# A change to a kernel

A Trainium2 kernel in Tile. Each change is traced through the code before it is run; then its result is given, and at the end why.

## The inputs

From the reference program:

~~~python
D_MODEL = 1024
BATCH = 1
SEQ = 512
DEPTH = 2
CHUNK = 64
Q_BLOCK = 128
EPS = 1e-6
NEG_INF = -1e30
MLA_HEADS = 8
QK_NOPE = 64
QK_ROPE = 32
V_HEAD = 64
Q_LORA = 256
KV_LORA = 128
ROPE_THETA = 10000.0
MLA_WIDTH = MLA_HEADS * V_HEAD
POOL_WINDOWS = (2, 4, 8, 16)
POOL_GROUPS = 4
POOL_GROUP_DIM = 64
POOL_WIDTH = POOL_GROUPS * POOL_GROUP_DIM
POOL_MAX_WIN = 16
SGU_BLOCK = 128
SGU_GROUPS = 4
SGU_GROUP_DIM = 64
SGU_WIDTH = SGU_GROUPS * SGU_GROUP_DIM
CONV_K = 3
CONV_WIDTH = 256
N_BRANCH = 4
D_FF = ((8 * D_MODEL + 3 * 256 - 1) // (3 * 256)) * 256
IN_SIZES = (Q_LORA, KV_LORA, QK_ROPE, POOL_WIDTH, SGU_WIDTH, SGU_WIDTH,
            CONV_WIDTH, CONV_WIDTH, CONV_WIDTH, N_BRANCH * D_MODEL)
IN_WIDTH = sum(IN_SIZES)
N_A = DEPTH // 2
N_B = DEPTH - N_A
LEFT_CHUNKS = 8
BAND = (LEFT_CHUNKS + 1) * CHUNK
PAD = LEFT_CHUNKS * CHUNK
D_RNN = D_MODEL
LRU_BLOCKS = 8
LRU_BW = D_RNN // LRU_BLOCKS
CONV_W = 4
LRU_C = 8.0
N_HEADS = 16
HEAD_DIM = D_MODEL // N_HEADS
def setup_inputs(seed=0):
    out = dict(first_inputs(seed))
    for name, value in second_inputs(seed + 1).items():
        if name != "x":
            out[name + "_2"] = value
    return out
def setup_inputs(seed=0):
    import zlib
    import numpy as np
    out = dict(_drawn_inputs(seed))
    spreads = {}
    factors = {'g_cq': 6.738,
     'g_ckv': 4.102,
     'a_norm_2': 4.298,
     'a_conv_b_2': 3.94,
     'a_b_gate_2': 8.0,
     'kv_norm_2': 8.0,
     'k_norm_2': 8.0,
     'b_norm_2': 8.0,
     'b_q_norm_2': 8.0,
     'b_rel_bias_2': 8.0}
    for name, (base, spread) in spreads.items():
        noise = np.random.default_rng([zlib.crc32(name.encode()), seed]).standard_normal(out[name].shape)
        drawn = base * np.exp(spread * noise) if base else spread * noise
        out[name] = __import__('jax').numpy.asarray(drawn.astype(out[name].dtype))
    for name, factor in factors.items():
        out[name] = (out[name] * factor).astype(out[name].dtype)
    return out
~~~

## The kernel

This version passes the check below. Parts that the changes do not touch are left out, as marked.

~~~python
import math
from contextlib import ExitStack
import numpy as np
import concourse.bass as bass
import concourse.tile as tile
from concourse import mybir
F32 = mybir.dt.float32
F32R = mybir.dt.float32r
I32 = mybir.dt.int32
AF = mybir.ActivationFunctionType
ALU = mybir.AluOpType
AX = mybir.AxisListType.X
PSUM = bass.MemoryType.PSUM
P = 128
T = 512
D = 1024
KT = 8
EPS = 1e-6
NEG = -1e30
NHID1 = 22
NHID2 = 32
ALL, H0, H1, ALLP = slice(0, 512), slice(0, 256), slice(256, 512), slice(0, P)
H64 = slice(0, 64), slice(64, P)
_COLS = {}
def _layout(where, names):
    o = 0
    for name, n in names:
        _COLS[name] = (where, o, n)
        o += n
    return o
NPRM = _layout(
# ... lines 32 to 45 left out
NTAB = _layout(1, [("ident", 128), ("dup", 128), ("rope", 512), ("inv16", 32)])
WIDE = {"wide": ("mm", "mm", "mm", "s", "s", "o"), "rec": ("mm", "mm", "mm", "o", "t", "t")}
class Norm:
    pass
class Net:
    def __init__(self, ctx, tc, d, out):
        self.tc, self.nc, self.d, self.out = tc, tc.nc, d, out
        self.base = ctx.enter_context(tc.tile_pool(name="base", bufs=1))
        self.psum = ctx.enter_context(tc.tile_pool(name="psum", bufs=1, space=PSUM))
        self.prm = self.base.tile([P, NPRM], F32, name="prm")
        self.tab = self.base.tile([P, NTAB], F32, name="tab")
        self.uid = 0
        self.wide = 0
        self.after = []
    def name(self, s):
        self.uid += 1
        return f"{s}_{self.uid}"
    def c(self, name, a=0, b=None):
        where, o, n = _COLS[name]
        return (self.tab if where else self.prm)[:, o + a:o + (n if b is None else b)]
    def ps(self, tag, shape=(P, T)):
        if tag in WIDE:
            tag = WIDE[tag][self.wide % 6]
            self.wide += 1
        bufs = {"mm": 3, "s": 2, "o": 1, "t": 2}[tag]
        return self.psum.tile(list(shape), F32, tag=tag, bufs=bufs, name=self.name("ps_" + tag))
    def t(self, pool, tag, bufs, shape=(P, T), dt=F32):
        return pool.tile(list(shape), dt, tag=tag, bufs=bufs, name=self.name(tag))
    def pair(self, pool, tag, bufs, shape=(P, T)):
        return self.t(pool, tag + "h", bufs, shape, F32R), self.t(pool, tag + "l", bufs, shape, F32R)
    def split(self, hl, src, scale=None, eng=None):
        nc = self.nc
        h, l = hl
        if scale is None:
            a = nc.scalar.activation(out=h, in_=src, func=AF.Copy)
            b = (eng or nc.vector).tensor_tensor(out=l, in0=src, in1=h.bitcast(F32), op=ALU.subtract)
        else:
            a = nc.scalar.activation(out=h, in_=src, func=AF.Copy, scale=scale)
            b = nc.vector.scalar_tensor_tensor(out=l, in0=src, scalar=scale, in1=h.bitcast(F32),
                                               op0=ALU.mult, op1=ALU.subtract)
        return a, b
    def split_values(self, v, src, eng=None):
        src = src.rearrange("p (j h c) -> p j h c", j=2, h=2)
        self.split((v[:, :, 0::3], v[:, :, 1:3]), src, eng=eng)
    def load(self, src, n, gains=None, pool=None, tag="", cap=1024, raw_bufs=3, bufs=3, fix=None, raw=None, pool_cols=0):
        pool = pool or self.base
        raw = self.t(*((raw or ("raw" + tag, pool))[::-1]), raw_bufs, (P, 1024 if raw else cap))
        h, l = self.pair(pool, "w" + tag, bufs, (P, cap))
        self.nc.sync.dma_start(out=raw[:, :n], in_=src)
        if fix is not None:
            fix(raw)
        with ExitStack() as st:
            if self.after:
                for ins in self.after.pop():
                    st.enter_context(self.tc.issue_after(ins.ins))
            if gains is not None:
                k = gains.shape[-1]
                v = raw[:, :n].rearrange("p (k c) -> p k c", k=k)
                self.nc.gpsimd.tensor_tensor(out=v, in0=v, in1=gains[:, :, None].to_broadcast([P, k, n // k]),
                                             op=ALU.mult)
            if pool_cols:
                self.nc.scalar.activation(out=h[:, :n], in_=raw[:, :n], func=AF.Copy)
                for a, b, eng in ((0, n - pool_cols, self.nc.vector), (n - pool_cols, n, self.nc.gpsimd)):
                    if a < b:
                        eng.tensor_tensor(out=l[:, a:b], in0=raw[:, a:b], in1=h[:, a:b].bitcast(F32), op=ALU.subtract)
            else:
                self.split((h[:, :n], l[:, :n]), raw[:, :n])
        return h[:, :n], l[:, :n]
    def mm3(self, ps, a, b, first, last):
        mm = self.nc.tensor.matmul
        mm(out=ps, lhsT=a[0], rhs=b[0], start=first, stop=False)
        mm(out=ps, lhsT=a[0], rhs=b[1], start=False, stop=False)
        mm(out=ps, lhsT=a[1], rhs=b[0], start=False, stop=last)
    def gemm(self, ws, xs, tag="wide", halves=False, pss=None, behind=()):
        pss = pss or [self.ps(tag) for _ in ws]
        n = len(xs)
        for cs in (H0, H1) if halves else (ALL,):
            for k in range(n):
                s = slice(k * P, (k + 1) * P)
                with ExitStack() as st:
                    for a, ins in behind:
                        if ins is not None and k >= a:
                            st.enter_context(self.tc.issue_after(ins.ins))
                    for ps, (h, l) in zip(pss, ws):
                        x = (xs[k][0][:, cs], xs[k][1][:, cs]) if halves else xs[k]
                        self.mm3(ps[:, cs] if halves else ps, (h[:, s], l[:, s]), x, k == 0, k == n - 1)
        return pss
    def gemm_steps(self, w, xs, tag):
        ps = self.ps(tag)
        for k, x in enumerate(xs):
            s = slice(k * P, (k + 1) * P)
            self.mm3(ps, (w[0][:, s], w[1][:, s]), x, k == 0, k == len(xs) - 1)
            yield
        return ps
# ... lines 140 to 152 left out
    def stats(self, r, S, n, cs):
        nc = self.nc
        i0, i1 = cs.start // P, cs.stop // P
        ps = self.ps("t")
        for i in range(i0, i1):
            self.summed = nc.tensor.matmul(out=ps[:, i:i + 1], lhsT=S[:, i * P:(i + 1) * P],
                                           rhs=self.c("ones", 0, 1), start=True, stop=True)
        self.rsqrt(r[:, i0:i1], ps[:, i0:i1], i1 - i0, 1.0 / n)
        return self.spread(r, range(i0, i1))[:, cs]
    def spread(self, r, tiles):
        ps = self.ps("t")
        for i in tiles:
            self.turned = self.nc.tensor.transpose(out=ps[:, i * P:(i + 1) * P],
                                                   in_=r[:, i:i + 1].to_broadcast([P, P]), identity=self.c("ident"))
        return ps
    def square_into(self, S, src, first, eng=None):
        nc = self.nc
        if first:
            nc.scalar.activation(out=S, in_=src, func=AF.Square)
        else:
            q = self.t(self.base, "sq", 2)[:, :S.shape[-1]]
            nc.scalar.activation(out=q, in_=src, func=AF.Square)
            (eng or nc.gpsimd).tensor_tensor(out=S, in0=S, in1=q, op=ALU.add)
    def norm_begin(self, g):
        n = Norm()
        n.g, n.xs = g, [None] * KT
        n.S = self.t(self.base, "S", 2)
        n.r = self.t(self.base, "r", 2, (P, 4))
        n.rb = self.t(self.base, "rb", 2)
        return n
    def norm_split(self, n, k, cs):
        if n.xs[k] is None:
            n.xs[k] = self.pair(self.base, "x", KT)
        h, l = n.xs[k]
        x = self.x[k][:, cs]
        return self.split((h[:, cs], l[:, cs]), x, n.g[:, k:k + 1] if n.g is not None else None)
    def norm_step(self, n, k, cs):
        self.norm_split(n, k, cs)
        self.square_into(n.S[:, cs], self.x[k][:, cs], k == 0)
    def norm_end(self, n, cs):
        self.nc.scalar.activation(out=n.rb[:, cs], in_=self.stats(n.r, n.S, D, cs), func=AF.Copy)
    def update(self, fs, rb, n, cs):
        nc = self.nc
        for k in range(KT):
            f, x = fs[k][:, cs], self.x[k][:, cs]
            nc.vector.tensor_tensor(out=f, in0=f, in1=rb, op=ALU.mult)
            nc.gpsimd.tensor_tensor(out=x, in0=x, in1=f, op=ALU.add)
            last = self.norm_split(n, k, cs)
        return last
    def scores(self, it, qb):
        nc = self.nc
        w = (qb + 1) * P
        s = self.ps("s")
        qs = slice(qb * P, w)
        q, k, rows = it["q"], it["k"], it["rows"]
        self.mm3(s[:, :w], (q[0][rows, qs], q[1][rows, qs]), (k[0][rows, :w], k[1][rows, :w]), True, True)
        bias = it.get("bias")
        if bias is None:
            nc.vector.memset(s[0:64, w - 64:w], NEG)
        else:
            pass
        m = self.t(self.base, "mx", 6, (P, 1))
        p = self.t(it["pool"], "p", it.get("p", 3))
        sm = self.t(self.base, "sm", 6, (P, 1))
        if bias is None:
            nc.vector.reduce_max(out=m, in_=s[:, :w], axis=AX, negate=True)
            nc.scalar.activation(out=p[:, :w], in_=s[:, :w], func=AF.Exp, bias=m, accum_out=sm)
        else:
            nc.vector.tensor_tensor_reduce(out=p[:, :w], in0=s[:, :w], in1=bias[:, 512 - w:], scale=-1.0,
                                           scalar=3e38, op0=ALU.add, op1=ALU.min, accum_out=m)
            nc.scalar.activation(out=p[:, :w], in_=p[:, :w], func=AF.Exp, bias=m, scale=-1.0, accum_out=sm)
        nc.vector.reciprocal(out=sm, in_=sm)
        if qb == 3:
            nc.scalar.activation(out=p, in_=p, func=AF.Copy, scale=sm)
        else:
            nc.vector.tensor_scalar(out=p[:, :w], in0=p[:, :w], scalar1=sm, scalar2=None, op0=ALU.mult)
        return p
    def turn(self, it, qb, p):
        nc = self.nc
        if qb == 0:
            it["pt"] = self.pair(it["pool"], "pt", 1, (P, 13, P))
        pth, ptl = it["pt"]
        pt = self.ps("t")
        for kb in range(qb + 1):
            ks = slice(kb * P, (kb + 1) * P)
            self.mark = nc.tensor.transpose(out=pt[:, ks], in_=p[:, ks], identity=self.c("ident"))
        dst = slice(qb, qb + 3 * qb + 1, 3)
        src = pt[:, :(qb + 1) * P].rearrange("p (k c) -> p k c", c=P)
        self.split((pth[:, dst], ptl[:, dst]), src)
        if qb == 3:
            o = self.ps("o")
            for kb in range(4):
                bs = slice(4 * kb, 4 * kb + 4 - kb)
                for pt in (pth, ptl):
                    nc.tensor.matmul(out=o[:, kb * P:], lhsT=it["v"](kb), rhs=pt[:, bs],
                                     start=kb == 0 and pt is pth, stop=kb == 3 and pt is ptl)
            a, b = (slice(0, 64), slice(64, 128))[::it["step"]]
            f = self.t(it["pool"], "of", it.get("of", 1))
            nc.scalar.activation(out=f[a], in_=o[b], func=AF.Copy)
            it["done"](o[a], f[a], a)
    def heads(self, items, filler, held=99):
        pend = []
        def turn():
            self.turn(*pend.pop(0))
        steps = iter(range(99))
        def fill():
            with self.tc.issue_after(self.mark.ins) if next(steps) >= held else ExitStack():
                next(filler, None)
        items[0]["prep"](items[0])
        for n, it in enumerate(items):
            for qb in range(4):
                pend.append((it, qb, self.scores(it, qb)))
                fill()
                if len(pend) > 2:
                    turn()
                if qb == 1 and n + 1 < len(items):
                    items[n + 1]["prep"](items[n + 1])
                fill()
        while pend:
            fill()
            turn()
            fill()
        for _ in filler:
            pass
    def mix(self, l, gnext):
        nc, tc, d = self.nc, self.tc, self.d
        V, S_, G = nc.vector, nc.scalar, nc.gpsimd
        N = self.norm
        xs, r, rb = N.xs, N.r, N.rb
        keep = ExitStack()
        mp = keep.enter_context(tc.tile_pool(name=f"mix{l}", bufs=1, reuse_waits="tile"))
        aout = [self.t(mp, "aout", 4) for _ in range(4)]
        outs = {}
        chunk = lambda i: self.load(d["w_in"][l, i], 1024, pool_cols=1024 if 6 <= i < 16 else 0)
        keep_hp = ExitStack()
        with tc.tile_pool(name=f"att{l}", bufs=1, reuse_waits="tile") as ap:
            wide = lambda: self.t(ap, "tt", 5, (P, 528))
            tmp = lambda: wide()[:, :T]
            f2 = [tmp(), tmp(), tmp(), tmp()]
            Sq, Sk = self.t(self.base, "S", 2), self.t(self.base, "S", 2)
# ... lines 293 to 295 left out
            V.tensor_tensor(out=f2[2], in0=self.first[2], in1=rb, op=ALU.mult)
            self.square_into(Sk, f2[2], True)
            pk = self.gemm(self.ahead, xs, "mm")[0]
            V.tensor_tensor(out=f2[3], in0=pk, in1=rb, op=ALU.mult)
            G.tensor_tensor(out=f2[3], in0=f2[3], in1=self.c("rope"), op=ALU.mult)
            pv = [self.ps("s", (P, 2, 256)) for _ in range(2)]
            for c in range(2):
                wh, wl = chunk(4 + c)
                for k in range(4):
                    x = xs[c * 4 + k]
                    ws = slice(k * 256, (k + 1) * 256)
                    for i in range(4):
                        ts = slice(i * P, (i + 1) * P)
                        self.mm3(pv[i // 2][:, i % 2], (x[0][:, ts], x[1][:, ts]), (wh[:, ws], wl[:, ws]),
                                 c == k == i % 2 == 0, c == 1 and k == 3 and i % 2 == 1)
            rl = self.t(self.base, "r8", 1, (P, 8))
            ps = self.ps("t")
            for j, S in enumerate((Sq, Sk)):
                for i in range(4):
                    nc.tensor.matmul(out=ps[:, 4 * j + i:4 * j + i + 1], lhsT=S[:, i * P:(i + 1) * P],
                                     rhs=self.c("inv", j, j + 1), start=True, stop=True)
            self.rsqrt(rl, ps[:, :8], 8, 1.0)
            pq, pl = self.spread(rl, range(4)), self.spread(rl[:, 4:], range(4))
            turned = self.turned.ins
            cq = [self.pair(ap, "cq", 2) for _ in range(2)]
            ckv, kr = self.pair(ap, "ckv", 1), self.pair(ap, "kr", 1)
            for k in range(2):
                V.tensor_tensor(out=f2[k], in0=pq, in1=f2[k], op=ALU.mult)
# ... lines 324 to 330 left out
            hp = keep_hp.enter_context(tc.tile_pool(name=f"heads{l}", bufs=1, reuse_waits="tile"))
            keys = [self.pair(hp, f"k{n}", 1) for n in range(3)]
            for rows, k in ((H64[1], keys[0]), (H64[0], keys[1])):
                self.split((k[0][rows], k[1][rows]), pr[rows], scale=96 ** -0.5)
            for a, b in zip(keys[2], keys[1]):
                G.tensor_copy(out=a[H64[0]], in_=b[H64[0]])
            rope = self.t(hp, "rope", 1)
            nc.sync.dma_start(out=rope, in_=d["rope"])
            ss = self.t(hp, "ss", 1, (P, 4))
            vv = [self.t(hp, "p", 3) for _ in range(2)]
            for i in range(4):
                f = vv[i // 2][:, i % 2 * 256:i % 2 * 256 + 256]
                S_.activation(out=f, in_=pv[i // 2][:, i % 2], func=AF.Copy, scale=r[:, i:i + 1])
                sq = self.t(self.base, "sq", 2)[:, :256]
                S_.activation(out=sq, in_=f, func=AF.Square, accum_out=ss[:, i:i + 1])
            r2 = self.t(hp, "rv", 1, (P, 4))
            self.rsqrt(r2, ss, 4, 1.0 / 256)
            vn = [v.rearrange("p c q -> p (c q)") for v in self.pair(hp, "pt", 1, (P, 13, P))]
            for i in range(4):
                s = slice(i * 256, (i + 1) * 256)
                self.split((vn[0][:, s], vn[1][:, s]), vv[i // 2][:, i % 2 * 256:i % 2 * 256 + 256],
                           scale=r2[:, i:i + 1])
            def blank(raw):
                G.memset(raw[64:128, :512].rearrange("p (g i) -> p g i", i=P)[:, :, 0:64], 0.0)
            bb = self.t(hp, "p", 3)[:, :256]
            nc.sync.dma_start(out=bb, in_=d["sgu_b"][l])
            us = []
            for j in (6, 7):
                w = chunk(j)
                with tc.issue_after(turned) if j == 7 else ExitStack():
                    ps = self.gemm([w], xs, "mm")[0]
                us.append(tmp())
                V.tensor_tensor(out=us[-1], in0=ps, in1=rb, op=ALU.mult)
            def gating():
                wh, wl = self.load(d["sgu_w"][l], 512, fix=blank)
                for ct in range(2):
                    f = self.t(mp, f"c{ct}", 1)
                    ws = slice(ct * 256, (ct + 1) * 256)
                    for half in range(2):
                        ps = self.ps("s", (P, 2, 2, P))
                        for n in range(2):
                            cs = slice((half * 2 + n) * 256 + ct * P, (half * 2 + n) * 256 + ct * P + P)
                            self.mm3(ps[:, n], (vn[0][:, cs], vn[1][:, cs]), (wh[:, ws], wl[:, ws]), True, True)
                        for g in range(2):
                            rows = slice(g * 64, g * 64 + 64)
                            V.scalar_tensor_tensor(
                                out=f[rows, half * 256:half * 256 + 256].rearrange("p (n i) -> p n i", i=P),
                                in0=ps[rows, :, g], scalar=self.c(f"g_sgu_v{l}", ct, ct + 1)[rows],
                                in1=bb[rows, None, ct * P:ct * P + P].to_broadcast([64, 2, P]), op0=ALU.mult,
                                op1=ALU.add)
                    G.tensor_tensor(out=f, in0=f, in1=us[ct], op=ALU.mult)
                    outs[f"c{ct}"] = f
            val = [None]
            def values(grp):
                wv = self.load(d["w_v"][l, grp], 256, pool=hp, tag="q", cap=384, raw_bufs=1, bufs=2)
                val[0] = self.t(ap, "v", 1, (P, 4, 2, 4, 64), F32R)
                for i in range(0, 4, 2):
                    ps = self.ps("mm", (P, 2, 256))
                    for n in range(2):
                        ts = slice((i + n) * P, (i + n + 1) * P)
                        self.mm3(ps[:, n], (ckv[0][:, ts], ckv[1][:, ts]), wv, True, True)
                    for n in range(2):
                        self.split_values(val[0][:, i + n], ps[:, n])
            def prep(it):
                j, odd = divmod(it["hd"], 2)
                w = d["w_qk"][l, j]
                wh, wl = self.load(w[:, 384:] if odd else w[:, :384], 256 if odd else 384, pool=hp, tag="q", cap=384,
                                   raw_bufs=1, bufs=2)
                ps = self.ps("mm")
                for k in range(2):
                    s = slice(k * P, (k + 1) * P)
                    self.mm3(ps, (wh[:, s], wl[:, s]), cq[k], k == 0, k == 1)
                it["q"] = self.pair(hp, "q", 2)
                f = self.t(hp, "of", 1)
                V.tensor_tensor(out=f, in0=ps, in1=rope if odd else self.c("rope"), op=ALU.mult)
                self.split(it["q"], f)
                it["k"] = keys[odd * (1 + j % 2)]
                if not odd:
                    ps = self.ps("mm")
                    self.mm3(ps, (wh[:, 256:], wl[:, 256:]), ckv, True, True)
                    for rows, k in zip(H64, (keys[0], keys[1 + j % 2])):
                        self.split((k[0][rows], k[1][rows]), ps[rows], scale=96 ** -0.5)
            def item(hd):
                j = hd // 2
                def done(o, f, rows):
                    V.tensor_tensor(out=aout[j][rows], in0=o, in1=f, op=ALU.add)
                    if hd == 3:
                        values(1)
                return dict(hd=hd, step=1 - hd % 2 * 2, rows=ALLP, pool=hp, prep=prep, done=done,
                            v=lambda kb: val[0][:, kb, j % 2, hd % 2 * 2:hd % 2 * 2 + 2])
            def branches():
                pp, pc = [], []
                for ct in range(2):
                    pp = yield from self.gemm_steps(chunk(8 + ct), xs, "mm")
                    z = wide()
                    G.memset(z[:, 0:16], 0.0)
                    V.tensor_tensor(out=z[:, 16:], in0=pp, in1=rb, op=ALU.mult)
                    s, pooled, fin = wide(), wide(), wide()
                    acc = z
                    for step in range(2 + 2 * ct):
                        sh = 1 << step
                        nxt = s if step % 2 == 0 else pooled
                        lo = 2 * sh - 1
                        rows = slice(64, P) if step == 1 + 2 * ct else ALLP
                        G.tensor_tensor(out=nxt[rows, lo:], in0=acc[rows, lo:], in1=acc[rows, lo - sh:528 - sh],
                                        op=ALU.add)
                        prev, acc = acc, nxt
                    for rows, a in ((slice(0, 64), prev), (slice(64, P), acc)):
                        V.tensor_scalar(out=fin[rows, :T], in0=a[rows, 16:],
                                        scalar1=self.c("invw", ct, ct + 1)[rows], scalar2=None, op0=ALU.mult)
                        V.tensor_tensor(out=fin[rows, :16], in0=a[rows, 16:32],
                                        in1=self.c("inv16", ct * 16, ct * 16 + 16)[rows], op=ALU.mult)
                    V.tensor_tensor(out=fin[:, :T], in0=fin[:, :T], in1=z[:, 16:], op=ALU.subtract)
                    hl = (self.t(ap, "tt", 5, (P, 528), F32R)[:, :T], self.t(ap, "tt", 5, (P, 528), F32R)[:, :T])
                    self.split(hl, fin[:, :T])
                    w = self.load(d["pool_w"][l, :, ct * P:(ct + 1) * P], P, pool=hp, tag="q", cap=384, raw_bufs=1, bufs=2)
                    ps = self.ps("mm")
                    self.mm3(ps, w, hl, True, True)
                    f = self.t(mp, f"b{ct}", 1)
                    S_.activation(out=f, in_=ps, func=AF.Copy, scale=self.c(f"pool_scale{l}", ct, ct + 1))
                    outs[f"b{ct}"] = f
                for ct in range(2):
                    a, z, y = tmp(), wide(), tmp()
                    f = self.t(mp, f"d{ct}", 1)
                    G.memset(z[:, 0:2], 0.0)
                    for n, dst in ((0, a), (1, z[:, 2:514]), (2, f)):
                        ps = yield from self.gemm_steps(chunk(10 + 3 * ct + n), xs, "mm")
                        V.tensor_tensor(out=dst, in0=ps, in1=rb, op=ALU.mult)
                    G.tensor_tensor(out=z[:, 2:514], in0=z[:, 2:514], in1=a, op=ALU.mult)
                    cw = lambda k: self.c(f"conv_w{l}", k * 2 + ct, k * 2 + ct + 1)
                    S_.activation(out=y, in_=z[:, 0:512], func=AF.Copy, scale=cw(0))
                    for k in (1, 2):
                        V.scalar_tensor_tensor(out=y, in0=z[:, k:k + 512], scalar=cw(k), in1=y, op0=ALU.mult,
                                               op1=ALU.add)
                    G.tensor_tensor(out=f, in0=f, in1=y, op=ALU.mult)
                    outs[f"d{ct}"] = f
            values(0)
            items = [item(hd) for hd in range(8)]
            prep(items[0])
            items[0]["prep"] = lambda it: None
            gating()
            self.heads(items, branches())
            keep_hp.close()
        with tc.tile_pool(name=f"gate{l}", bufs=1, reuse_waits="tile") as gp:
            early = [self.gemm([chunk(16 + n)], xs, "mm")[0] for n in range(3)]
            br = {}
            for nm, fs in (("c", [outs["c0"], outs["c1"]]), ("b", [outs["b0"], outs["b1"]]),
                           ("d", [outs["d0"], outs["d1"]]), ("a", aout)):
                br[nm] = []
                for j, f in enumerate(fs):
                    if j % 2 == 0:
                        both = self.pair(gp, "wf", 5, (P, 2, T))
                    hl = (both[0][:, j % 2], both[1][:, j % 2])
                    self.split(hl, f)
                    br[nm].append(hl)
            ms = []
            for i in range(KT):
                m = self.t(gp, "m", 2)
                wo = None
                for n, nm in enumerate("cbda"):
                    ps = early.pop(0) if early else self.gemm([chunk(16 + i * 4 + n)], xs)[0]
                    g = self.t(gp, "g", 2)
                    V.tensor_tensor(out=g, in0=ps, in1=rb, op=ALU.mult)
                    S_.activation(out=g, in_=g, func=AF.Tanh, scale=0.5)
                    if nm == "a":
                        w = self.load(d["w_br"][l, i, :, 768:], 512)
                    else:
                        wo = wo or self.load(d["w_br"][l, i, :, :768], 768)
                        w = (wo[0][:, n * 256:n * 256 + 256], wo[1][:, n * 256:n * 256 + 256])
                    ps = self.gemm([w], br[nm])[0]
                    if n == 0:
                        V.scalar_tensor_tensor(out=m, in0=g, scalar=1.0, in1=ps, op0=ALU.add, op1=ALU.mult)
                    else:
                        V.scalar_tensor_tensor(out=g, in0=g, scalar=1.0, in1=ps, op0=ALU.add, op1=ALU.mult)
                        G.tensor_tensor(out=m, in0=m, in1=g, op=ALU.add)
                hl = self.pair(gp, "m_", 8)
                self.split(hl, m, scale=0.5)
                ms.append(hl)
            fs = [self.t(mp, tag, 4 if tag == "aout" else 1) for tag in ["aout"] * 4 + ["b0", "b1", "c0", "c1"]]
            def evac(S, i, ps, cs):
                S_.activation(out=fs[i][:, cs], in_=ps, func=AF.Copy, scale=self.c(f"g_post_mix{l}", i, i + 1))
                self.square_into(S[:, cs], ps, i == 0, V)
            self.closing(gp, 5, lambda i, **kw: self.load(d["w_out"][l, i], 1024, **kw), ms, evac, fs, gnext)
        keep.close()
    def closing(self, pool, nf, chunk, xs, evac, fs, gnext):
        nc, tc = self.nc, self.tc
        S = self.t(self.base, "S", 2)
        self.wide = 0
        for i in range(KT - 4):
            evac(S, i, self.gemm([chunk(i)], xs)[0], ALL)
        own = dict(pool=pool, tag="f", bufs=nf, raw=("raw", self.base))
        ws = [chunk(KT - 4, **own)] + [chunk(i) for i in range(KT - 3, KT)]
        first = [self.load(src, 1024, **own) for src in gnext[1][:3]]
        n = self.norm_begin(gnext[0])
        r = self.t(self.base, "r2", 2, (P, 4))
        for cs in (H0, H1):
            half = [(a[:, cs], b[:, cs]) for a, b in xs]
            for j, w in enumerate(ws):
                behind = [(0, self.summed if j else None), (0, self.turned if j == 3 else None)] if cs is H1 else []
                ps = self.gemm([w], half, pss=[self.ps("wide", (P, 256))], behind=behind)[0]
                evac(S, KT - 4 + j, ps, cs)
            nc.scalar.activation(out=n.rb[:, cs], in_=self.stats(r, S, D, cs), func=AF.Copy)
        for cs in (H0, H1):
            last = self.update(fs, n.rb[:, cs], n, cs)
        self.after = [last]
# ... lines 536 to 541 left out
        self.after = [(self.rooted,)] * 9 + [last] * 2
        self.norm = n
    def ffn(self, l, gnext):
        nc, tc, d = self.nc, self.tc, self.d
        V, S_, G = nc.vector, nc.scalar, nc.gpsimd
        xs, rb = self.norm.xs, self.norm.rb
        with tc.tile_pool(name=f"ffn{l}", bufs=1, reuse_waits="tile") as fp:
# ... lines 549 to 577 left out
            def evac(S, i, ps, cs):
                f = fs[i][:, cs]
                V.tensor_tensor(out=f, in0=ps, in1=f, op=ALU.add)
                self.square_into(S[:, cs], f, i == 0, V)
                S_.activation(out=f, in_=f, func=AF.Copy, scale=self.c(f"g_post_ffn{l}", i, i + 1))
            self.closing(fp, 4, chunk, hid, evac, fs, gnext)
    def recurrent(self, gnext):
        nc, tc, d = self.nc, self.tc, self.d
        V, S_, G = nc.vector, nc.scalar, nc.gpsimd
        xs, rb = self.norm.xs, self.norm.rb
        with tc.tile_pool(name="rec", bufs=1, reuse_waits="tile") as rp:
# ... lines 589 to 611 left out
            A, B, U = [], [], []
            Q = [self.t(rp, "Q", 2, (P, 4, T)) for _ in range(2)]
            def gates(h):
                return self.load(d["a_w_gate"][h], 1024, pool=rp, tag="g", bufs=1, raw=("raw", self.base))
            def lru(i, ps):
# ... lines 617 to 627 left out
                return wg, y, hl
            def post(i, wg, y, hl):
                pg = []
                for half in range(2):
# ... lines 632 to 650 left out
            def gelu(i, ps):
                u = self.t(rp, "y3", 4)
                w = self.t(rp, "U", 9)
                V.tensor_tensor(out=u, in0=ps, in1=rb, op=ALU.mult)
                S_.activation(out=w, in_=u, func=AF.Square)
                V.scalar_tensor_tensor(out=w, in0=w, scalar=1.0 / 0.044715, in1=u, op0=ALU.add, op1=ALU.mult)
                S_.activation(out=w, in_=w, func=AF.Tanh, scale=math.sqrt(2.0 / math.pi) * 0.044715)
                V.scalar_tensor_tensor(out=w, in0=w, scalar=1.0, in1=u, op0=ALU.add, op1=ALU.mult)
                U.append(w)
            def state(i):
                e1, e2 = G if i < 4 else (V, V, G, V)[i - 4], G if i < 4 else (G, G, V, V)[i - 4]
                e1.tensor_tensor(out=B[i], in0=B[i], in1=Q[i // 4][:, i % 4], op=ALU.mult)
                V.tensor_tensor_scan(out=B[i], data0=A[i], data1=B[i], initial=0.0, op0=ALU.mult, op1=ALU.add)
                e2.tensor_tensor(out=U[i], in0=U[i], in1=B[i], op=ALU.mult)
                hl = (self.t(rp, "U", 9, dt=F32R), self.t(rp, "A", 8, dt=F32R))
                self.split(hl, U[i], scale=0.5)
                gs.append(hl)
# ... lines 668 to 670 left out
            def fetch():
                if order:
                    ahead.append(self.load(d["a_w_in"][order.pop(0)], 1024, pool_cols=1024))
            def one():
                fetch()
                return self.gemm([ahead.pop(0)], xs, "rec")[0]
# ... lines 677 to 715 left out
    def mlp(self, l, gnext=None):
        nc, tc, d = self.nc, self.tc, self.d
        V, S_, G = nc.vector, nc.scalar, nc.gpsimd
        xs, rb = self.norm.xs, self.norm.rb
        with tc.tile_pool(name=f"mlp{l}", bufs=1, reuse_waits="tile") as fp:
# ... lines 721 to 750 left out
    def attention(self, gnext):
        nc, tc, d = self.nc, self.tc, self.d
        V, S_, G = nc.vector, nc.scalar, nc.gpsimd
        xs, r = self.norm.xs, self.norm.r
        with tc.tile_pool(name="att", bufs=1, reuse_waits="tile") as ap:
            gqk = self.t(ap, "gqk", 1, (P, 1))
            V.scalar_tensor_tensor(out=gqk, in0=self.c("q_norm"), scalar=0.125, in1=self.c("k_norm"),
                                   op0=ALU.mult, op1=ALU.mult)
            def project(which, qt, tag):
                g = self.c("b_norm" if which == 2 else "kv_norm")
                pss = [self.ps(tag, (P, 2, 256)) for _ in range(2)]
# ... lines 762 to 772 left out
                return pss
            def headed(which, qt, res):
                pss = yield from project(which, qt, "s" if which == 2 and qt == 0 else "mm")
                st = self.t(ap, "st", 2, (P, 4, 4))
# ... lines 777 to 794 left out
                for j in range(2):
# ... lines 796 to 803 left out
                    res.append(hl)
            def values(qt, res):
                pss = yield from project(1, qt, "mm")
                val = self.t(ap, "v", 2, (P, 4, 2, 4, 64), F32R)
                for i in range(4):
                    if i % 2 == 0:
                        f = self.t(ap, "qr", 3, (P, 2, 4, 64)).rearrange("p n h c -> p n (h c)")
                    S_.activation(out=f[:, i % 2], in_=pss[i // 2][:, i % 2], func=AF.Copy, scale=r[:, i:i + 1])
                    self.split_values(val[:, i], f[:, i % 2])
                res.append(val)
            def quarter(qt, res):
                k, q, v = [], [], []
                yield from headed(0, qt, k)
                yield from headed(2, qt, q)
                res.extend((k, q, v))
                if qt < 3:
                    yield from values(qt, v)
            os_ = [None] * 8
            bias = [self.t(ap, f"bias{n}", 1) for n in range(2)]
            for b in bias:
                G.memset(b[:, :256], 0.0)
            def out(k0, nk, c0, n=None):
                per = 8 // nk
                for i in range(KT):
                    if i % per == 0:
                        w = self.load(d["w_o"][c0 + i // per], 1024)
                    s = slice((i % per) * nk * P, (i % per + 1) * nk * P)
                    ps = yield from self.gemm_steps((w[0][:, s], w[1][:, s]), os_[k0:k0 + nk], "mm")
                    V.tensor_tensor(out=self.x[i], in0=ps, in1=self.x[i], op=ALU.add)
                    if n is not None:
                        self.norm_step(n, i, ALL)
# ... lines 835 to 837 left out
            for qt in range(4):
                nxt = []
                k, q, val = cur
                items = []
                for hh in range(4):
                    hd = qt * 4 + hh
                    def prep(it, hd=hd):
                        b = bias[hd % 2]
                        nc.sync.dma_start(out=b[:, 256:], in_=d["bias"][hd])
                        G.tensor_scalar(out=b[:, 256:], in0=b[:, 256:], scalar1=b[:, 256:257], scalar2=None,
                                        op0=ALU.subtract)
                        G.memset(b[0:64, 448:], NEG)
                        it["bias"] = b
                    def done(o, f, rows, hd=hd):
                        j = hd // 2
                        if hd % 2 == 0:
                            os_[j] = self.pair(ap, "o", 6) if j < 6 else self.pair(ap, "k", 4)
                        V.tensor_tensor(out=f, in0=o, in1=f, op=ALU.add)
                        self.split((os_[j][0][rows], os_[j][1][rows]), f, eng=G)
                    items.append(dict(p=4, step=1 - hh % 2 * 2, q=q[hh // 2], k=k[hh // 2], rows=slice((hh % 2) * 64, (hh % 2) * 64 + 64),
                                      pool=ap, prep=prep, done=done,
                                      v=lambda kb, hh=hh, val=val: val[0][:, kb, hh // 2, hh % 2 * 2:hh % 2 * 2 + 2]))
                def filler():
                    if qt < 3:
                        yield from quarter(qt + 1, nxt)
                    else:
                        yield from values(3, val)
                        yield from out(0, 4, 0)
                        yield from out(4, 2, 4)
                self.heads(items, filler(), 20 if qt == 3 else 99)
                cur = nxt
            n = self.norm_begin(gnext[0])
            for _ in out(6, 2, 6, n):
                pass
            self.norm_end(n, ALL)
            self.norm = n
    def run(self, stages=None):
        nc, d = self.nc, self.d
        self.x = [self.t(self.base, "xf", KT) for _ in range(KT)]
        nc.sync.dma_start(out=self.prm, in_=d["prm"])
        gs = lambda n, l="": self.c(f"{n}{l}")
        wi, gu, ai = d["w_in"], d["w_gu"], d["a_w_in"]
        todo = [
            (lambda g: self.mix(0, g), gs("g_pre_mix", 0), [wi[0, i] for i in range(4)]),
            (lambda g: self.ffn(0, g), gs("g_pre_ffn", 0), [gu[0, i % 2, i // 2] for i in range(4)]),
            (lambda g: self.mix(1, g), gs("g_pre_mix", 1), [wi[1, i] for i in range(4)]),
            (lambda g: self.ffn(1, g), gs("g_pre_ffn", 1), [gu[1, i % 2, i // 2] for i in range(4)]),
            (self.recurrent, gs("a_norm"), [ai[8], ai[9], ai[10], ai[11]], "mm"),
            (lambda g: self.mlp(0, g), gs("mlp_norm", 0), []),
            (self.attention, None, []),
            (lambda g: self.mlp(1, g), gs("mlp_norm", 1), []),
        ]
        stages = list(range(8)) if stages is None else stages
        first = []
        self.norm = self.norm_begin(todo[stages[0]][1])
        for k in range(KT):
            if k < len(todo[stages[0]][2]):
                first.append(self.load(todo[stages[0]][2][k], 1024))
            nc.sync.dma_start(out=self.x[k], in_=d["x"][k])
            self.norm_step(self.norm, k, ALL)
        nc.sync.dma_start(out=self.tab, in_=d["tab"])
        self.dup = self.base.tile([P, P], F32R, name="dup")
        nc.scalar.activation(out=self.dup, in_=self.c("dup"), func=AF.Copy)
        self.norm_end(self.norm, ALL)
        if first:
            self.first, self.ahead = self.gemm(first[:3], self.norm.xs), first[3:]
        for a, b in zip(stages, stages[1:] + [None]):
            if b is None and a != 7:
                b = 7
            todo[a][0](todo[b][1:] if b is not None else None)
# ... lines 908 to 910 left out
def build(tc, d, out, stages=None):
    with ExitStack() as ctx:
        Net(ctx, tc, d, out).run(stages)
def _fm(w):
    k, n = w.shape
    return w.reshape(k // P, P, n // P, P).transpose(2, 1, 0, 3).reshape(n // P, P, k)
def _pv(v):
    return v.reshape(-1, P).T
def _rope():
    inv = np.float32(10000.0) ** (-np.arange(0, 32, 2, dtype=np.float32) / np.float32(32))
    ang = np.arange(T, dtype=np.float32)[:, None] * inv[None, :]
    cos, sin = np.cos(ang).T, np.sin(ang).T
    return np.concatenate([np.ones((64, T)), cos, cos, -sin, sin]).astype(np.float32)
def arrange(inp):
    f = {k: np.asarray(v) for k, v in inp.items()}
    cst = np.zeros((P, NPRM), np.float32), np.zeros((P, NTAB), np.float32)
    def put(name, a):
        where, o, n = _COLS[name]
        cst[where][:, o:o + n] = a
# ... lines 930 to 942 left out
    for l in range(2):
        for n in ("g_pre_mix", "g_cq", "g_ckv", "pool_scale", "g_sgu_v", "g_post_mix", "g_pre_ffn", "g_post_ffn"):
            put(f"{n}{l}", _pv(f[n][l]))
        put(f"conv_w{l}", _pv(f["conv_w"][l].reshape(-1)))
        put(f"mlp_norm{l}", _pv(f["mlp_norm_2"][l]))
    for n in ("a_norm", "a_conv_w", "a_conv_b", "a_lambda", "kv_norm", "b_norm"):
        put(n, _pv(f[n + "_2"].reshape(-1)))
    bg = f["a_b_gate_2"][0].reshape(8, 2, P)
    put("a_b_gate", bg.transpose(2, 1, 0).reshape(P, 16))
    put("q_norm", np.tile(f["b_q_norm_2"][0], 2)[:, None])
    put("k_norm", np.tile(f["k_norm_2"], 2)[:, None])
    a = {"prm": cst[0], "tab": cst[1], "rope": np.roll(_rope(), 64, axis=0), "x": np.ascontiguousarray(f["x"][0].T).reshape(KT, P, T)}
    w = f["w_in"]
    o = np.cumsum([0, 256, 128, 32, 256, 256, 256, 256, 256, 256, 4096])
    col = lambda l, j: w[l][:, o[j]:o[j + 1]]
    w_in, w_qk, w_v, w_br = [], [], [], []
    for l in range(2):
        kr = col(l, 2)
        z = np.zeros((D, 64), np.float32)
        sv = col(l, 5).reshape(2, 4, P, 256).transpose(0, 2, 1, 3).reshape(2, P, 1024)
        cb, cc, cx = (_fm(col(l, j)) for j in (6, 7, 8))
        gates = _fm(col(l, 9)).reshape(4, 8, P, 1024)[[2, 1, 3, 0]].transpose(1, 0, 2, 3).reshape(32, P, 1024)
        w_in.append(np.concatenate([
            _fm(col(l, 0)), _fm(col(l, 1)), _fm(np.concatenate([z, kr, kr[:, 16:], kr[:, :16]], axis=1)), sv,
            _fm(col(l, 4)), _fm(col(l, 3)),
            np.stack([cc[0], cx[0], cb[0], cc[1], cx[1], cb[1]]), gates]))
        uq = f["w_uq"][l].reshape(256, 8, 96)
        uq = np.concatenate([uq, uq[:, :, 80:96], uq[:, :, 64:80]], axis=2)
        ukv = f["w_ukv"][l].reshape(P, 8, P)
        uq[:, 1::2] = np.roll(uq[:, 1::2], 64, axis=2)
        uq = uq.reshape(2, P, 4, 2, P).transpose(2, 3, 1, 0, 4).reshape(4, 2, P, 256)
        uk = ukv[:, :, :64].reshape(P, 4, P).transpose(1, 0, 2)
        w_qk.append(np.concatenate([uq[:, 0], uk, uq[:, 1]], axis=2))
        w_v.append(ukv[:, :, 64:].reshape(P, 2, 256).transpose(1, 0, 2))
        w_br.append(np.concatenate([_fm(f["w_br_" + n][l]) for n in "cbda"], axis=2))
    a["w_in"], a["w_qk"], a["w_v"], a["w_br"] = (np.stack(v) for v in (w_in, w_qk, w_v, w_br))
    a["sgu_w"] = f["sgu_w"].transpose(0, 3, 1, 2).reshape(2, P, 512)
    a["sgu_b"] = np.repeat(f["sgu_b"].reshape(2, 2, 2, P).transpose(0, 2, 1, 3), 64, axis=1).reshape(2, P, 256)
    pw = np.zeros((2, P, 2, P), np.float32)
    for g in range(4):
        s = slice((g % 2) * 64, (g % 2) * 64 + 64)
        pw[:, s, g // 2, s] = f["pool_w"][:, g]
    a["pool_w"] = pw.reshape(2, P, 256)
    a["w_out"] = np.stack([_fm(f["w_out"][l]) for l in range(2)])
    a["w_gu"] = np.stack([np.stack([_fm(f["w_ffn_gate"][l]), _fm(f["w_ffn_up"][l])]) for l in range(2)])
    a["w_down"] = np.stack([_fm(f["w_ffn_down"][l]) for l in range(2)])
    a["a_w_in"] = _fm(f["a_w_in_2"][0])
    a["a_w_gate"] = f["a_w_gate_2"][0].reshape(2, 4, P, 256).transpose(0, 2, 1, 3).reshape(2, P, 1024)
    a["a_w_out"] = _fm(f["a_w_out_2"][0])
    tm = lambda m: m.reshape(2, 4, P, 4, 256).transpose(3, 0, 2, 1, 4).reshape(4, 2, P, 1024)
    kv = f["w_kv_2"]
    a["w_qkv"] = np.stack([tm(kv[:, :D]), tm(kv[:, D:]), tm(f["b_w_q_2"][0])])
    q, k = np.arange(P)[:, None], np.arange(256)[None, :] - P
    a["bias"] = f["b_rel_bias_2"][0][:, np.clip(q - k, -63, 128) + 63]
    wo = f["b_w_o_2"][0].reshape(8, P, 8, P)
    part = lambda k, n: wo[k:k + n].reshape(n, P, n, 8 // n, P).transpose(2, 1, 3, 0, 4).reshape(n, P, 1024)
    a["w_o"] = np.concatenate([part(0, 4), part(4, 2), part(6, 2)])
    a["w_up"] = np.stack([_fm(f["w_up_2"][l]) for l in range(2)])
    a["w_down2"] = np.stack([_fm(f["w_down_2"][l]) for l in range(2)])
    return {k: np.ascontiguousarray(v) for k, v in a.items()}
def kernel(**inputs):
    import concourse.bacc as _bacc
# ... lines 1005 to 1007 left out
    for name, a in arrange(inputs).items():
        arrays[f"in_{name}"] = a
        d[name] = nc.dram_tensor(f"in_{name}", a.shape, mybir.dt.from_np(a.dtype), kind="ExternalInput").ap()
    out = nc.dram_tensor("out_0_dram", (KT, P, T), F32, kind="ExternalOutput").ap()
    with tile.TileContext(nc, schedule_with_timeline_sim=True) as tc:
        build(tc, d, out)
    r = _run(nc, [arrays], core_ids=[0])
    return np.ascontiguousarray(r.results[0]["out_0_dram"].reshape(D, T).T)[None]
~~~

## The check

Each version is built for the chip and then run in the instruction-level simulator with its race detector on. The run must end, and the outputs must be finite and agree with the reference within bounds. A version can fail by a data race, a semaphore race, a deadlock, NaN or inf, wrong values, a read of memory that it has not written, or a refusal by the build. The simulator fills memory that was never written with NaN and refuses most reads of bytes that still belong to an earlier tile. Tile gives a tile its slot at its first write; tiles of one tag take their slots in the order in which the code first writes them, while other ready work may be reordered; a deadlock over slots is found when the kernel is built. The race detector takes semaphore waits and drains, with what follows from them, as order. Queue order serves between TensorE's matmuls and transposes, except in the row-tile case below; on another engine it does not order a compute instruction's write after an earlier compute instruction's read, whatever the distance. It also counts as data races, when nothing orders them, two engines on one PSUM bank and 32-partition quadrant, reads included; two matmuls from different row tiles of one tiling mode into one bank and quadrant; and two Pool instructions in which different Q7 cores both read or both write the same 16 partitions, the cores being counted from each operand's start partition. A wait on an engine's compute instruction covers its earlier compute instructions. Most reads of SBUF or PSUM bytes last written under another tensor's name are refused, padding included.

## Change 1, to the kernel above

~~~diff
--- before.py
+++ after.py
@@ -250,20 +250,23 @@
             f = self.t(it["pool"], "of", it.get("of", 1))
             nc.scalar.activation(out=f[a], in_=o[b], func=AF.Copy)
             it["done"](o[a], f[a], a)
-    def heads(self, items, filler, held=99):
-        pend = []
+    def heads(self, items, filler, held=99, hi=1000, depth=2):
+        pend, marks = [], []
         def turn():
-            self.turn(*pend.pop(0))
+            with self.tc.high_priority(offset=hi):
+                self.turn(*pend.pop(0))
+            marks.append(self.mark.ins)
         steps = iter(range(99))
         def fill():
-            with self.tc.issue_after(self.mark.ins) if next(steps) >= held else ExitStack():
+            with self.tc.issue_after(marks[-1]) if next(steps) >= held and marks else ExitStack():
                 next(filler, None)
         items[0]["prep"](items[0])
         for n, it in enumerate(items):
             for qb in range(4):
-                pend.append((it, qb, self.scores(it, qb)))
+                with self.tc.high_priority(offset=hi):
+                    pend.append((it, qb, self.scores(it, qb)))
                 fill()
-                if len(pend) > 2:
+                if len(pend) > depth:
                     turn()
                 if qb == 1 and n + 1 < len(items):
                     items[n + 1]["prep"](items[n + 1])
@@ -380,17 +383,15 @@
                                 op1=ALU.add)
                     G.tensor_tensor(out=f, in0=f, in1=us[ct], op=ALU.mult)
                     outs[f"c{ct}"] = f
-            val = [None]
-            def values(grp):
-                wv = self.load(d["w_v"][l, grp], 256, pool=hp, tag="q", cap=384, raw_bufs=1, bufs=2)
-                val[0] = self.t(ap, "v", 1, (P, 4, 2, 4, 64), F32R)
-                for i in range(0, 4, 2):
-                    ps = self.ps("mm", (P, 2, 256))
-                    for n in range(2):
-                        ts = slice((i + n) * P, (i + n + 1) * P)
-                        self.mm3(ps[:, n], (ckv[0][:, ts], ckv[1][:, ts]), wv, True, True)
-                    for n in range(2):
-                        self.split_values(val[0][:, i + n], ps[:, n])
+            val = [None] * 4
+            def values(j):
+                wv = self.load(d["w_v"][l, j], P, pool=hp, tag="q", cap=384, raw_bufs=1, bufs=2)
+                v = val[j] = self.t(ap, "v", 2, (P, 4, 4, 64), F32R)
+                ps = self.ps("mm", (P, 4, P))
+                for i in range(4):
+                    ts = slice(i * P, (i + 1) * P)
+                    self.mm3(ps[:, i], (ckv[0][:, ts], ckv[1][:, ts]), wv, True, True)
+                self.split((v[:, :, 0::3], v[:, :, 1:3]), ps.rearrange("p i (h c) -> p i h c", c=64))
             def prep(it):
                 j, odd = divmod(it["hd"], 2)
                 w = d["w_qk"][l, j]
@@ -406,6 +407,8 @@
                 self.split(it["q"], f)
                 it["k"] = keys[odd * (1 + j % 2)]
                 if not odd:
+                    if j:
+                        values(j)
                     ps = self.ps("mm")
                     self.mm3(ps, (wh[:, 256:], wl[:, 256:]), ckv, True, True)
                     for rows, k in zip(H64, (keys[0], keys[1 + j % 2])):
@@ -414,14 +417,15 @@
                 j = hd // 2
                 def done(o, f, rows):
                     V.tensor_tensor(out=aout[j][rows], in0=o, in1=f, op=ALU.add)
-                    if hd == 3:
-                        values(1)
                 return dict(hd=hd, step=1 - hd % 2 * 2, rows=ALLP, pool=hp, prep=prep, done=done,
-                            v=lambda kb: val[0][:, kb, j % 2, hd % 2 * 2:hd % 2 * 2 + 2])
+                            v=lambda kb: val[j][:, kb, hd % 2 * 2:hd % 2 * 2 + 2])
             def branches():
                 pp, pc = [], []
+                mix = []
                 for ct in range(2):
                     pp = yield from self.gemm_steps(chunk(8 + ct), xs, "mm")
+                    while mix:
+                        mix.pop()()
                     z = wide()
                     G.memset(z[:, 0:16], 0.0)
                     V.tensor_tensor(out=z[:, 16:], in0=pp, in1=rb, op=ALU.mult)
@@ -440,21 +444,25 @@
                                         scalar1=self.c("invw", ct, ct + 1)[rows], scalar2=None, op0=ALU.mult)
                         V.tensor_tensor(out=fin[rows, :16], in0=a[rows, 16:32],
                                         in1=self.c("inv16", ct * 16, ct * 16 + 16)[rows], op=ALU.mult)
-                    V.tensor_tensor(out=fin[:, :T], in0=fin[:, :T], in1=z[:, 16:], op=ALU.subtract)
+                    G.tensor_tensor(out=fin[:, :T], in0=fin[:, :T], in1=z[:, 16:], op=ALU.subtract)
                     hl = (self.t(ap, "tt", 5, (P, 528), F32R)[:, :T], self.t(ap, "tt", 5, (P, 528), F32R)[:, :T])
                     self.split(hl, fin[:, :T])
                     w = self.load(d["pool_w"][l, :, ct * P:(ct + 1) * P], P, pool=hp, tag="q", cap=384, raw_bufs=1, bufs=2)
-                    ps = self.ps("mm")
-                    self.mm3(ps, w, hl, True, True)
-                    f = self.t(mp, f"b{ct}", 1)
-                    S_.activation(out=f, in_=ps, func=AF.Copy, scale=self.c(f"pool_scale{l}", ct, ct + 1))
-                    outs[f"b{ct}"] = f
+                    def mixed(ct=ct, w=w, hl=hl):
+                        ps = self.ps("mm")
+                        self.mm3(ps, w, hl, True, True)
+                        f = self.t(mp, f"b{ct}", 1)
+                        S_.activation(out=f, in_=ps, func=AF.Copy, scale=self.c(f"pool_scale{l}", ct, ct + 1))
+                        outs[f"b{ct}"] = f
+                    mix.append(mixed)
                 for ct in range(2):
                     a, z, y = tmp(), wide(), tmp()
                     f = self.t(mp, f"d{ct}", 1)
                     G.memset(z[:, 0:2], 0.0)
                     for n, dst in ((0, a), (1, z[:, 2:514]), (2, f)):
                         ps = yield from self.gemm_steps(chunk(10 + 3 * ct + n), xs, "mm")
+                        while mix and n == 1:
+                            mix.pop()()
                         V.tensor_tensor(out=dst, in0=ps, in1=rb, op=ALU.mult)
                     G.tensor_tensor(out=z[:, 2:514], in0=z[:, 2:514], in1=a, op=ALU.mult)
                     cw = lambda k: self.c(f"conv_w{l}", k * 2 + ct, k * 2 + ct + 1)
@@ -469,7 +477,7 @@
             prep(items[0])
             items[0]["prep"] = lambda it: None
             gating()
-            self.heads(items, branches())
+            self.heads(items, branches(), 99, 1000, 2)
             keep_hp.close()
         with tc.tile_pool(name=f"gate{l}", bufs=1, reuse_waits="tile") as gp:
             early = [self.gemm([chunk(16 + n)], xs, "mm")[0] for n in range(3)]
@@ -864,7 +872,7 @@
                         yield from values(3, val)
                         yield from out(0, 4, 0)
                         yield from out(4, 2, 4)
-                self.heads(items, filler(), 20 if qt == 3 else 99)
+                self.heads(items, filler(), 20 if qt == 3 else 99, 1000, 2)
                 cur = nxt
             n = self.norm_begin(gnext[0])
             for _ in out(6, 2, 6, n):
@@ -973,7 +981,7 @@
         uq = uq.reshape(2, P, 4, 2, P).transpose(2, 3, 1, 0, 4).reshape(4, 2, P, 256)
         uk = ukv[:, :, :64].reshape(P, 4, P).transpose(1, 0, 2)
         w_qk.append(np.concatenate([uq[:, 0], uk, uq[:, 1]], axis=2))
-        w_v.append(ukv[:, :, 64:].reshape(P, 2, 256).transpose(1, 0, 2))
+        w_v.append(ukv[:, :, 64:].reshape(P, 4, P).transpose(1, 0, 2))
         w_br.append(np.concatenate([_fm(f["w_br_" + n][l]) for n in "cbda"], axis=2))
     a["w_in"], a["w_qk"], a["w_v"], a["w_br"] = (np.stack(v) for v in (w_in, w_qk, w_v, w_br))
     a["sgu_w"] = f["sgu_w"].transpose(0, 3, 1, 2).reshape(2, P, 512)
~~~

### Trace

1. The diff, in order.
 - `heads`: new `hi`, `depth`; `scores` and `turn` under `high_priority`; `marks` replaces the direct use of `self.mark`.
 - `values(grp)` becomes `values(j)`: w_v is loaded per pair of heads, P columns, SBUF tags "wqh"/"wql"/"rawq" in hp; `v` is (P,4,4,64) with 2 slots; one PSUM tile (P,4,P), tag "mm".
 - `prep`: for even heads with j>0, `values(j)` comes between the q product and the k product.
 - `done`: no `values(1)`; the `v=` lambda reads `val[j]`.
 - `branches`: the pool product (`mixed`) is deferred into `mix` and popped after a later `gemm_steps`; one subtract moves from V to G.
 - Both `heads` calls pass 99 or 20, then 1000, 2.
 - `arrange`: w_v becomes (4,P,128) per layer.

2. `heads`. `depth=2` keeps the old `len(pend) > 2`. With held=99, `next(steps) >= held` is never reached in `mix`: 8 items times 8 fills is 64, plus the tail's few. With held=20, `marks` is non-empty long before fill 20 (first turn at qb 2 of item 0). `marks[-1]` is the last transpose of the latest turn, as `self.mark` was. The priority wrappers alter only the order of ready work. Nothing fails in this hunk on the printed lines.

3. `values(j)` shapes. `ukv[:, :, 64:]` is (128,8,64); reshape (P,4,P) puts heads 2j and 2j+1 in block j, and the transpose gives (4,P,128). `load(..., P, ...)` fits cap 384. The PSUM tile is 4*128*4 = 2048 bytes, one bank. Its four column groups run one after another, each start/stop closed by `mm3`, so a later clear of the written bits does not break an earlier finished sum. The rearranged `ps` is (P,4,2,64); `v[:, :, 0::3]` and `v[:, :, 1:3]` are both (P,4,2,64). Positions are h0,l0,l1,h1, and `hd % 2 * 2` takes 0:2 or 2:4, a matching pair whose `step` gives the h/l order as before. The space for `v` is 2 slots of 4 KiB against 1 of 8 KiB: equal.

4. Slots of `v`. val[0] in slot 0, val[1] in slot 1, val[2] wants slot 0. Item 1's qb 3 turn is issued in n=2 at qb 1, and `values(2)` is issued from `prep(items[4])` in n=3 at qb 1, later. val[3] likewise follows item 3's last turn, issued in n=4 at qb 1, while `prep(items[6])` comes in n=5. The rotation holds.

5. The moved subtract. `fin`, `z` are SBUF tiles, so GpSimd may take them; both start at partition 0, so each core keeps its own 16 partitions, and Tile draws the cross-engine edges from V's writes. It closes.

6. The deferred pool product: does its weight `w` outlive its two slots in tag "q"? Count the fills. `fill()` runs twice per qb, so item n has fills 8n to 8n+7, and `prep(items[n+1])` falls between fills 8n+2 and 8n+3. `gemm_steps` yields 8 times (xs has KT=8).
 - Fills 0 to 7: ct=0 gemm, k=0..7.
 - Fill 8: that gemm returns, `mix` is empty, the pooling runs, pool_w for ct=0 is loaded, `mix.append(mixed)`; then the ct=1 chunk and its k=0.
 - Fills 9 to 15: k=1..7.
 - Fill 16: the gemm returns; `while mix: mix.pop()()` issues the pool product.
 Between fills 10 and 11, `prep(items[2])` runs (n=1, qb 1): item 2 is even with j=1, so it loads w_qk and then calls `values(1)`, which loads w_v.

7. List the tiles of tags "wqh"/"wql" (bufs=2) in order: wv0 (slot 0), w item 0 (slot 1), w item 1 (slot 0, after fill 2), pool_w 0 (slot 1, fill 8), w item 2 (slot 0, after fill 10), wv1. The sixth tile needs a slot that is either pool_w 0's or w item 2's.
 - pool_w 0 is released by its last reader, `self.mm3(ps, w, hl, True, True)` inside `mixed`, issued at fill 16.
 - w item 2 is released by its last reader, `self.mm3(ps, (wh[:, 256:], wl[:, 256:]), ckv, True, True)`, issued after `values(j)` in the same `prep`.

8. Could the scheduler run one of those readers early, ahead of wv1? Both write a fresh `self.ps("mm")`. Tiles of one tag are first written in code order. The "mm" tile of `values(1)` is made and first written by `self.mm3(ps[:, i], ..., wv, True, True)` before the k product's "mm" tile and before `mixed`'s "mm" tile. That matmul reads wv1, whose first write needs the slot. So the circle is: wv1's write waits for a slot; the slot waits for the k product or the pool product; each waits for its turn in tag "mm" behind `values(1)`'s tile; that tile's first write waits for wv1. Three PSUM slots do not help, because the order of first writes binds, not the number of slots. High priority is on `scores` and `turn` only and does not touch the circle.

9. Is it independent of the pool product? Without it, pool_w 0 would be read before w item 2 is loaded and its slot would come free for wv1, while w item 2 kept the other until its k product; that would work. The deferral is therefore what takes the last slot. In the earlier version the pool product was issued directly after its load, and `values(1)` ran from `done`.

10. The second deferral: pool_w 1 is loaded at fill 16 and read at fill 32, since `mix and n == 1` pops only after the second conv gemm. In between come w item 3 (after fill 18), then w item 4 and wv2 (after fill 26). The same shortage would recur, but the first is met earlier.

11. Weighing. The values' shapes, the rotation of `v`, the moved subtract and the fill holds all close. The cycle of steps 7 and 8 holds on any schedule, in layer 0, and needs no left-out line. Deadlocks over slots are found while building, so the forecast is a deadlock at build time, before any value is computed.

Verdict before the run: it deadlocks (chance of passing: 4 in 100).

### Result

The version deadlocked.

~~~text
DeadlockException: Deadlock detected!
Tile rawq_237_1038 (needed by I-1041, InstDMACopy from kernel.py::94) is waiting for a slot of tag 'rawq' of pool 'heads0' (bufs=1); all of that tag's slots are held by rawq_207_921.
Tile wqh_208_922 (needed by I-925, InstActivation from kernel.py::80) is waiting for a slot of tag 'wqh' of pool 'heads0' (bufs=2); all of that tag's slots are held by wqh_186_844, wqh_201_903.
Tile wh_362_1501 (needed by I-1504, InstActivation from kernel.py::107) is waiting for a slot of tag 'wh' of pool 'base' (bufs=3); all of that tag's slots are held by wh_245_1050, wh_280_1185, wh_323_1356.
Tile raw_465_1939 (needed by I-1942, InstDMACopy from kernel.py::94) is waiting for a slot of tag 'raw' of pool 'base' (bufs=3); all of that tag's slots are held by raw_361_1500, raw_402_1665, raw_437_1800.
Tile tt_234_1024 (needed by I-1029, InstTensorScalarPtr from kernel.py::443) is waiting for a slot of tag 'tt' of pool 'att0' (bufs=5); all of that tag's slots are held by tt_183_839, tt_184_840, tt_231_1019, tt_232_1022, tt_233_1023.
If the tiles on a line above must be live at the same time, raise bufs= for their tag or give some of them another tag.
  line 1020, in kernel: with tile.TileContext(nc, schedule_with_timeline_sim=True) as tc:
~~~

## Trying a fix

Steps 7 and 8 found it: `wqh_208_922` is wv1, and its two holders are `wqh_186_844` (pool_w 0) and `wqh_201_903` (item 2's weight). The other waits follow. A repair can let the k product release the second holder first; moving `values(j)` below it costs no space and keeps the deferral.

~~~diff
--- before.py
+++ after.py
@@ -408,10 +408,10 @@
                 it["k"] = keys[odd * (1 + j % 2)]
                 if not odd:
-                    if j:
-                        values(j)
                     ps = self.ps("mm")
                     self.mm3(ps, (wh[:, 256:], wl[:, 256:]), ckv, True, True)
                     for rows, k in zip(H64, (keys[0], keys[1 + j % 2])):
                         self.split((k[0][rows], k[1][rows]), ps[rows], scale=96 ** -0.5)
+                    if j:
+                        values(j)
             def item(hd):
                 j = hd // 2
~~~

With one slot kept by a deferred pool weight, the other now serves item 2's weight, then wv1, and later items 3 and 4, then wv2. In code order tag "tt" peaks at four of its five slots: `z`, `s`, `pooled` and `fin`, or two split tiles and `a`, `z`. No buffer grows, and `values(j)` still precedes the first turn that reads `val[j]`. The remaining risk is a fault in the left-out lines or a race that the build deadlock hid, such as one around the moved Pool subtract. That risk is modest. Chance of passing: 85 in 100.

The patched version passed the check.

The run confirms that with the k product ahead of `values(j)` both layers build and pass every check; the patched version was not run on a chip. The patch cures the fault. The priorities, the deferred pool product and the values per pair of heads all stay. It gives up issuing the values product ahead of the k product. `bufs=3` for the "q" weights was another possible place, at a cost in space. No run tested the moved subtract alone.

## Why change 1 failed

The rule comes from the check's statement: tiles of one tag are first written in code order, and a deadlock over slots is found when the kernel is built. A tile's slot comes free only after its last reader. Before the change two things kept the order open: the pool product followed its weight's load directly, and `values(1)` ran from `done`, outside any `prep` whose weight was still to be read.

On a chip. The build stops while the instructions are being ordered, so no program exists and nothing reaches a chip.

The trace in hindsight. Steps 7 and 8 decided the case and hold: the list of tiles gives the two holders and the waiter, and the wait through tag "mm" explains why neither holder was released. The fill counts of step 6 recompute.

Step 10's second shortage was not reached in the failing version, and the patched version does not have it: pool_w 1 still keeps one slot from fill 16 to fill 32, but item 4's weight is read out by its k product before `values(2)` loads wv2.

To carry over. When a change postpones the reader of a rotating tile, list the later loads of that tag up to the postponed reader, and check whether a load nested between another tile's write and its last read needs one slot more than `bufs`. Include the readers' own output tag, because its first-write order can keep a ready reader from releasing its slot.
